# A change to a kernel

A Trainium2 kernel in raw Bass. Each change is traced through the code before it is run; then its result is given, and at the end why.

## The inputs

From the reference program:

~~~python
D_MODEL = 2048
BATCH = 1
SEQ = 256
DEPTH = 2
EXPAND = 2
D_INNER = EXPAND * D_MODEL
CONV_K = 4
EPS = 1e-6
LRU_WIDTH = D_INNER // 2
LRU_BLOCKS = 16
LRU_BLOCK = LRU_WIDTH // LRU_BLOCKS
LRU_C = 8.0
MLSTM_WIDTH = D_INNER - LRU_WIDTH
MLSTM_HEADS = 4
MLSTM_DV = MLSTM_WIDTH // MLSTM_HEADS
MLSTM_DQK = MLSTM_DV // 2
MLSTM_CHUNK = 64
MLSTM_GATE_IN = MLSTM_HEADS * (2 * MLSTM_DQK + MLSTM_DV)
EVEN_IN = LRU_WIDTH + MLSTM_WIDTH + D_INNER
SSD_HEADDIM = 64
SSD_HEADS = D_INNER // SSD_HEADDIM
SSD_GROUPS = 8
SSD_HPG = SSD_HEADS // SSD_GROUPS
SSD_STATE = 128
SSD_CHUNK = 128
SSD_CONV_DIM = D_INNER + 2 * SSD_GROUPS * SSD_STATE
SSD_IN = D_INNER + SSD_CONV_DIM + SSD_HEADS
N_EVEN = (DEPTH + 1) // 2
N_ODD = DEPTH // 2
DEPTH_2 = 1
D_SSM = 1024
SSM_GROUP = 16
N_SSM_GROUPS = D_SSM // SSM_GROUP
SSM_STATE = 64
SSM_DT_MIN = 1e-3
SSM_DT_MAX = 1e-1
GLA_HEADS = 4
GLA_DK = 128
GLA_DV = 256
GLA_GATE_RANK = 16
GLA_GATE_NORM = 16.0
GLA_CHUNK = 32
DIFF_HEADS = 4
def setup_inputs(seed=0):
    out = dict(first_inputs(seed))
    for name, value in second_inputs(seed + 1).items():
        if name != "x":
            out[name + "_2"] = value
    return out
def setup_inputs(seed=0):
    import zlib
    import numpy as np
    out = dict(_drawn_inputs(seed))
    spreads = {}
    factors = {'e_lru_ba': 8.0, 'e_lru_bx': 6.327, 'diff_lam_q1_2': 3.238}
    for name, (base, spread) in spreads.items():
        noise = np.random.default_rng([zlib.crc32(name.encode()), seed]).standard_normal(out[name].shape)
        drawn = base * np.exp(spread * noise) if base else spread * noise
        out[name] = __import__('jax').numpy.asarray(drawn.astype(out[name].dtype))
    for name, factor in factors.items():
        out[name] = (out[name] * factor).astype(out[name].dtype)
    return out
~~~

## The kernel

This version passes the check below. Parts that the changes do not touch are left out, as marked.

~~~python
from collections import namedtuple
from contextlib import ExitStack
import numpy as np
from concourse import mybir
F32 = mybir.dt.float32
F32R = mybir.dt.float32r
ACT = mybir.ActivationFunctionType
ALU = mybir.AluOpType
AX = mybir.AxisListType.X
MUL, ADD, SUB, MAX, MIN = ALU.mult, ALU.add, ALU.subtract, ALU.max, ALU.min
UB = 8
NB = 7
# ... lines 13 to 39 left out
Tile = namedtuple("Tile", "kind args w c width x form")
Part = namedtuple("Part", "tile ks first last")
Go = namedtuple("Go", "chain args")
End = namedtuple("End", "chain args")
Now = namedtuple("Now", "step args")
# ... lines 45 to 52 stand in the diff
    return Tile(kind, args, w, c, width, x, form)
def whole(t, kt):
    return Part(t, list(range(kt)), True, True)
GATES = [(n, 0) for n in range(6)] + [(n, 1) for n in range(6)] + [(n, c) for n in range(6, 16) for c in range(2)]
SLOT = {g: i % 4 for i, g in enumerate(GATES)}
def gb(n):
    return whole(tile("gb", (n,), "gla_w_br_2", 128 * n, "gos"), 8)
def db(n):
    return whole(tile("db", (n,), "diff_w_br_2", 128 * n, "dos"), 8)
def plan():
    p = []
    first = [tile("xm", (0, j), "e_w_in", 2048 + 128 * j) for j in range(4)]
    p.append(Now("norm0", (0,)))
    for k in range(16):
        if k < 15:
            p.append(Now("norm0", (k + 1,)))
        if k == 15:
            p.append(Now("consts", ()))
            p.append(Now("nend", (0,)))
        for t in first:
            p.append(Part(t, [k], k == 0, k == 15))
    for h in range(5):
# ... lines 75 to 77 left out
        if h > 0:
            g = h - 1
            if h == 4:
                p.append(End("xm", (3, 3)))
# ... lines 82 to 89 left out
    p += [End("q", (3, 1)), End("k", (3, 1))] + [End("v", (3, j)) for j in range(4)] + [End("o", (3, 3))]
    p.append(Go("gates", ()))
    for j in range(16):
        p.append(whole(tile("z", (j,), "e_w_in", 6144 + 128 * j), 16))
    p += [End("z", (15,)), End("gates", ())]
    p += [Now("lru0", ()), Go("lruc", ()), Go("heads", ())]
    for q in range(9):
        if q < 8:
            p.append(whole(tile("xl", (2 * q,), "e_w_in", 128 * (2 * q)), 16))
        if q:
# ... lines 100 to 102 left out
            p.append(Go("tail", (q - 1,)))
        if q < 8:
# ... lines 105 to 107 left out
            if q:
                p.append(End("tail", (q - 1,)))
    p += [End("heads", ()), Now("x1", ())]
    p += out_proj("eo", "e_w_out", list(range(16, 32)) + list(range(14)), [14, 15], "ys1", [End("tail", (7,))])
    p.append(Now("st1", ()))
    dt = tile("dt", (), "o_w_in", 10240, width=64)
    p += [Part(dt, list(range(15)), True, False), Now("nend", (1,)), Part(dt, [15], False, True), Go("dts", ())]
    for g in range(8):
# ... lines 116 to 118 left out
        if g == 0:
            p.append(End("dts", ()))
        if g == 7:
            p.append(Now("x2", ()))
        for j in range(4):
            p.append(whole(tile("zs", (g, j), "o_w_in", 512 * g + 128 * j), 16))
            if j == 0:
# ... lines 126 to 140 stand in the diff
            p.append(Go("dec", (h,)))
        if h % 2 == 0:
            p.append(whole(tile("gv", (h // 2,), "w_in_2", 2048 + 512 * (h // 2), form="t", width=512), 16))
        p.append(whole(tile("gq", (h,), "w_in_2", 1024 + 128 * h), 16))
        p.append(whole(tile("gk", (h,), "w_in_2", 1536 + 128 * h), 16))
        for j in range(2):
            p.append(whole(tile("gr", (h, j), "w_in_2", 3072 + 256 * h + 128 * j), 16))
        if h == 0:
            p += [End("decs", ()), Go("dec", (0,))]
        p.append(End("dec", (h,)))
        if h > 1:
            p.append(End("gla", (h - 2,)))
        p.append(Go("gla", (h,)))
    p.append(Go("lam", ()))
    for h in range(4):
        if h % 2 == 0:
            p.append(whole(tile("dv", (h // 2,), "w_in_2", 6160 + 512 * (h // 2), form="t", width=512), 16))
        for j in range(2):
            p.append(whole(tile("dq", (h, j), "w_in_2", 4112 + 256 * h + 128 * j), 16))
        for j in range(2):
            p.append(whole(tile("dq", (h, 2 + j), "w_in_2", 5136 + 256 * h + 128 * j), 16))
        if h == 0:
            p += [End("gla", (2,)), End("lam", ()), Now("dbl", ())]
        elif h == 1:
            p.append(End("gla", (3,)))
        else:
            p.append(End("diff", (h - 2,)))
        p.append(Go("diff", (h,)))
    for n, c in GATES:
        p.append(whole(tile("g12", (n, c), "w_in_2", 7184 + 2048 * (c + 1) + 128 * n), 16))
        if (n, c) == (5, 0):
            p += [gb(4), gb(5), End("diff", (2,)), End("diff", (3,))]
        elif (n, c) in ((1, 0), (3, 0)):
            p += [gb(n - 1), gb(n)]
        elif (n, c) in ((1, 1), (3, 1), (5, 1)):
            p += [db(n - 1), db(n)]
        elif n > 5 and n % 2 and c:
            p += [gb(n - 1), gb(n), db(n - 1), db(n)]
    for n in range(16):
# ... lines 180 to 188 stand in the diff
    for i in range(43):
        if i:
            p.append(whole(tile("up", (i, 0), "ffn_w_up_2", 128 * i, form="w"), 16))
        p.append(whole(tile("up", (i, 1), "ffn_w_up_2", 5504 + 128 * i, form="w"), 16))
    dn = [tile("dn", (n,), "ffn_w_down_2", 128 * n, "hs", form="w") for n in range(16)]
    p += [Part(dn[n], list(range(42)), True, False) for n in range(2)] + [End("up", (42, 1))]
    p += [Part(dn[n], [42], False, True) for n in range(2)] + [whole(dn[n], 43) for n in range(2, 16)]
    p += [End("dn", (15,)), Now("last", ())]
    return p
def out_proj(kind, w, early, late, x, between):
    t = [tile(kind, (n,), w, 128 * n, x, form="w") for n in range(16)]
    p = [Part(t[n], early, True, False) for n in range(4)] + between
    p += [Part(t[n], late, False, True) for n in range(4)]
    p += [Part(t[n], early + late, True, True) for n in range(4, 16)]
    return p
# ... lines 204 to 216 left out
NUNITS = -(-len(ORDER) // UB)
assert len(ORDER) % UB == 0
# ... lines 219 to 257 left out
class Lane:
    def __init__(self, e, sem, marks):
        self.e, self.sem, self.n, self.marks, self.met = e, sem, 0, marks, {}
    def one(self, *names):
        self.n += 1
        for name in names:
            self.marks[name] = (self.sem, self.n)
        return self.sem, 1
    def note(self, name):
        self.marks[name] = (self.sem, self.n)
# ... lines 268 to 270 left out
    def wait_ge(self, sem, n):
        if self.met.get(sem.name, 0) < n:
            self.met[sem.name] = n
            self.e.wait_ge(sem, n)
# ... lines 275 to 279 left out
class Map:
    def __init__(self, nc, base, end):
        self.nc, self.at, self.end = nc, base, end
    def __call__(self, name, cols, dt=F32, rows=128):
        t = self.nc.alloc_sbuf_tensor_at(name, [rows, cols], dt, offset=self.at)
        self.at += (cols * 4 + 31) // 32 * 32
        assert self.at <= self.end, (name, self.at, self.end)
        return t[:, :]
def v3(ap, a):
    return ap.rearrange("p (a b) -> p a b", a=a)
def flat(ap):
    return ap.rearrange("p a b -> p (a b)")
def build(nc, args, out, scratch, sums):
    ctx = ExitStack()
    with ctx:
# ... lines 295 to 316 left out
        m = Map(nc, w1 + 5120, end)
        X0 = v3(m("X0", 16 * 256), 16)
        m = Map(nc, R0, end)
# ... lines 320 to 322 left out
        m = Map(nc, w1, end)
# ... lines 324 to 327 left out
        m = Map(nc, w1, end)
# ... lines 329 to 332 left out
        m = Map(nc, top_at, end)
        RC = m("RC", 512, rows=4)
        AT = m("AT", 8)
        m = Map(nc, w1, end)
# ... lines 337 to 346 left out
        m = Map(nc, m.at, top_at)
# ... lines 348 to 352 left out
        SPT = [m(f"SPt{i}", 16) for i in range(3)]
        m = Map(nc, XT, end)
        m.at += 2048
# ... lines 356 to 361 stand in the diff
        CSX, DTR = ZB[0:64, 0, :], ZB[0:64, 1, :]
        XDT = v3(m("XDT", 1024), 2)
        CBm = m("CBm", 384)
# ... lines 365 to 369 left out
        m = Map(nc, XT + 2048, end)
# ... lines 371 to 375 left out
        m = Map(nc, R0, end)
        GOS = v3(m("GOS", 8 * 512, F32R), 8)
        r1 = m.at
        m = Map(nc, R0 + 4096, r1)
        GX, GY, CUM = m("GX", 1024), m("GY", 1024), m("CUM", 1024)
        m = Map(nc, r1, end)
        PSM = v3(m("PSM", 16 * 256), 16)
        DOS = v3(m("DOS", 8 * 512, F32R), 8)
        r2 = m.at
        MS = v3(Map(nc, R0, end)("MS", 16 * 512, F32R), 16)
# ... lines 386 to 397 stand in the diff
        BX = [v3(m(f"BX{i}", 512), 2) for i in range(2)]
        BS = [v3(m(f"BS{i}", 512), 2) for i in range(2)]
        PT = m("PT", 256)
# ... lines 401 to 409 stand in the diff
        GR = [v3(m(f"GR{i}", 512), 2) for i in range(2)]
        GVT = [v3(m("GVT0", 1024), 2), v3(DBI, 2)]
        GE1s = [m("GE10", 256), GE11]
# ... lines 413 to 420 left out
        MAG = P1[2]
        OB = v3(m("OB", 512), 2)
        m = Map(nc, r1, r2)
# ... lines 424 to 428 left out
        DST, LQ, DNW = P1[0][:, 0:16], P1[0][:, 16:24], P1[0][:, 24:26]
        SG = DQ0
        VB = v3(flat(DVT0), 4)
        m = Map(nc, R0, XT)
# ... lines 433 to 440 left out
        raw_in = [sem(f"raw_in{i}") for i in range(NB)]
        csb_in = [sem(f"csb_in{i}") for i in range(NCSB)]
        loads = ["cst", "cv", "cs", "wif", "x1", "st1", "x2", "st2", "b1", "b2", "c1", "c2", "wg", "db", "x3"]
# ... lines 444 to 450 stand in the diff
            return marks[name if name in marks else name[0]] if counted else (sp_none, 0)
        def bank(*user):
            return PS[where[user]] if counted else PS[0]
# ... lines 454 to 459 left out
            return FW[:, k:k + 1] if L == 2 else cv(["e_norm", "o_norm", "", "norm_ffn"][L], k)
        ident, ones = cs("ident"), cs("ones")
        LAYER = {"e_w_in": 0, "o_w_in": 1, "w_in_2": 2, "ffn_w_up_2": 3}
# ... lines 463 to 478 stand in the diff
                where[user] = b
                return PS[b]
            def mm(dst, l, r, start=True, stop=True):
                return pe.e.matmul(dst, l, r, start=start, stop=stop, skip_group_check=True)
            def moving(t, k):
# ... lines 484 to 486 left out
                if t.x == "xc":
                    pe.wait_ge(*at("xc", t.args[0]))
                    return XCS[t.args[0] % 2][:, k, :]
                if t.x == "xm":
                    pe.wait_ge(*at("xmr", t.args[0]))
                    return XMS[t.args[0] % 2][:, k, :]
                if t.x == "lru":
                    pe.wait_ge(*at("xll", t.args[0]))
                    return YS1[:, t.args[0], :]
# ... lines 496 to 498 left out
                if t.x == "ys2":
                    pe.wait_ge(*at("y2", k // 4))
# ... lines 501 to 552 left out
            def nend(L):
                pe.wait_ge(*at("cs"))
                pe.wait_ge(*at("sq", L, 15))
                mm(take("side", "nsum", L)[:, 0:256], ones, RSB).then_inc(*pe.one(("nsum", L)))
                if L == 2:
                    pe.wait_ge(*at("sq1", L, 15))
                    mm(take("side", "nsum1", L)[:, 0:256], ones, RS1).then_inc(*pe.one(("nsum1", L)))
# ... lines 560 to 595 left out
            def heads(s):
                h, s = divmod(s, 16)
                Q, K, VT = QKV[h]
                if s == 0:
                    b0 = take("side", "at0", h)
                    pe.wait_ge(*at("rc"))
                    mm(b0, ident[0:4, h:h + 1].to_broadcast([4, 128]), RC).then_inc(*pe.one(("at0", h)))
# ... lines 603 to 607 left out
                    mm(b1[:, 256:384], K[:, 1, 128:256], Q[:, 1, 128:256], False, True).then_inc(*pe.one(("at1", h)))
# ... lines 609 to 633 left out
            def ssd(g, s):
# ... lines 635 to 666 left out
            def rst():
                b = take("side", "rst")
                pe.wait_ge(*at("rs", 2))
                mm(b[:, 0:1], RSB[0:1, 0:128], ones[0:1, 0:1])
                mm(b[:, 1:2], RSB[0:1, 128:256], ones[0:1, 0:1]).then_inc(*pe.one(("rst0",)))
            def ring3():
                rings.update(main=[0, 1, 2], side=[3, 4, 5, 6], y=[7])
            def ring4():
                rings.update(main=[0, 1, 2, 3], side=[4, 5, 6, 7], y=[])
            def s5(s):
                for m, r in s5_pairs(s):
                    ft = m // 2
                    pair = [(n, slice(32 * (n % 4), 32 * (n % 4) + 32)) for n in (2 * m, 2 * m + 1)]
                    if r == 0:
# ... lines 681 to 687 left out
                        x.then_inc(*pe.one(("bu", 2 * m), ("bu", 2 * m + 1)))
                    if r == 10:
# ... lines 690 to 693 left out
                        pe.wait_ge(*at("cc"))
# ... lines 695 to 698 left out
            def decs(s):
                if s == 3:
                    pe.wait_ge(*at("wg"))
                    pe.wait_ge(*at("alr"))
                    for i in range(2):
                        b = take("side", "dec", i)
                        mm(b[:, 0:256], WG[:, 256 * i:256 * i + 128], ALR)
                        mm(b[:, 256:512], WG[:, 256 * i + 128:256 * i + 256], ALR).then_inc(*pe.one(("dec", i)))
            def gla(h, s):
                hv, v_, GE1 = h % 2, GVT[h // 2], GE1s[h % 2]
                if s == 3:
# ... lines 710 to 716 left out
                    i.then_inc(*pe.one(("gs", h)))
# ... lines 718 to 725 left out
                if s == 12:
# ... lines 727 to 736 left out
                    i.then_inc(*pe.one(("go", h)))
                if s == 18:
                    kept.discard(holder_of("go", h))
                if s == 16:
# ... lines 741 to 743 left out
                    mm(b[:, 0:256], ones, SQ[:, 0, 256:512], False, True).then_inc(*pe.one(("gn", h)))
            def lam(s):
                if s == 2:
                    b = take("side", "lam")
                    pe.wait_ge(*at("lq"))
                    mm(b[:, 0:2], ones, LQ[:, 0:2]).then_inc(*pe.one(("lam",)))
            def diff(h, s):
# ... lines 751 to 763 left out
                if s == 9:
# ... lines 765 to 772 left out
                    i.then_inc(*pe.one(("do", h)))
                if s == 15:
                    kept.discard(holder_of("do", h))
                if s == 13:
# ... lines 777 to 779 left out
                    mm(b[:, 0:256], ones, SQ[:, 0, 256:512], False, True).then_inc(*pe.one(("dnm", h)))
            def last():
                pe.wait_ge(*at("sq", 4, 15))
                mm(take("side", "nsum", 4)[:, 0:256], ones, RSB).then_inc(*pe.one(("nsum", 4)))
# ... lines 784 to 787 left out
        def scalar(e):
# ... lines 789 to 801 left out
            def square(key, n, acc, slot, x, scale=1.0):
                if n == 0:
                    fn(acc, x, ACT.Square, (*key, 0), scale=scale)
                else:
                    if n > 2:
                        act.wait_ge(*at(key[0][:-1], key[1], n - 2))
# ... lines 808 to 816 left out
            def project(L, kind, n):
                act.wait_ge(*at("xa", L, n))
# ... lines 819 to 963 left out
            def ssd(g, s):
# ... lines 965 to 974 left out
                if s == 13:
                    act.wait_ge(*at("yz", g))
                    for w in range(2):
                        fn(SQ[:, w, :], flat(YB[:, 2 * w:2 * w + 2, :]), ACT.Square, ("ysqr", g))
# ... lines 979 to 983 left out
                    fn(YS2[:, 4 * g:4 * g + 4, 0:256], YB, ACT.Copy, ("y2h", g))
            def oo(n, s):
                project(2, "oo", n)
# ... lines 987 to 993 stand in the diff
                    fn(mag, mag, ACT.Exp, ("smg",))
                if s == 2:
                    act.wait_ge(*at("sth"))
                    fn(s1, th, ACT.Sin)
                    fn(c1, th, ACT.Sin, ("ssin",), scale=0.5)
            def gv(n, s):
                act.wait_ge(*at("tile", "gv", n))
                act.wait_ge(*at("rst"))
                fn(GVT[n][:, 0, :], bank("gv", n), ACT.Copy, ("free", "gv", n), scale=RST[:, 0:1])
                fn(GVT[n][:, 1, :], bank("gv", n, "b"), ACT.Copy, ("gvt", n), ("free", "gv", n, "b"), scale=RST[:, 1:2])
            def dv(n, s):
                act.wait_ge(*at("tile", "dv", n))
                fn(DVT[n][:, 0, :], bank("dv", n), ACT.Copy, ("free", "dv", n), scale=RST[:, 0:1])
                fn(DVT[n][:, 1, :], bank("dv", n, "b"), ACT.Copy, ("dvt", n), ("free", "dv", n, "b"), scale=RST[:, 1:2])
            def decs(s):
                if s == 4:
                    for h in range(4):
                        act.wait_ge(*at("dec", h // 2))
                        fn(GX[:, 256 * h:256 * h + 256], bank("dec", h // 2)[:, 256 * (h % 2):256 * (h % 2) + 256],
                           ACT.Identity, ("free", "dec", h // 2), bias=cv("gla_b", h))
# ... lines 1014 to 1018 left out
            def dec(h, s):
                GE1, DL, cum = GE1s[h % 2], DLs[h % 2], CUM[:, 256 * h:256 * h + 256]
                if s == 5:
                    act.wait_ge(*at("dcum", h))
                    if h > 1:
                        act.wait_ge(*at("go", h - 2))
                    if h:
                        act.wait_ge(*at("gs", h - 1))
# ... lines 1027 to 1030 left out
                    fn(DL.unsqueeze(2), lastc, ACT.Exp, ("decd", h), scale=1.0 / 16)
            def gla(h, s):
# ... lines 1033 to 1035 left out
                if s == 4:
                    act.wait_ge(*at("gs", h))
                    if h:
                        act.wait_ge(*at("kv", h - 1, 3))
                    b = bank("gs", h)
# ... lines 1041 to 1043 left out
                rms_tail(h, s - 13, "go", "gn", GOS, OB, "g")
            def rms_tail(h, s, bo, bn, OS, ob, key):
                if s == 0:
                    act.wait_ge(*at(bo, h))
                    fn(SQ[:, 0, :], bank(bo, h), ACT.Square, (key + "sqr", h))
                if s == 4:
                    act.wait_ge(*at(bn, h))
                    rsqrt(RS4, bank(bn, h)[:, 0:256], 256, (key + "rs", h), ("free", bn, h))
                if s == 5:
                    act.wait_ge(*at(key + "ob", h))
                    fn(OS[:, 2 * h:2 * h + 2, 0:256], ob, ACT.Copy, (key + "osh", h))
            def lam(s):
                if s == 3:
                    act.wait_ge(*at("lam"))
                    fn(LQ[:, 2:4], bank("lam")[:, 0:2], ACT.Exp, ("lexp",), ("free", "lam"))
            def diff(h, s):
# ... lines 1060 to 1066 left out
                if s == 7:
                    act.wait_ge(*at("dw", h))
                    if h:
                        act.wait_ge(*at("do", h - 1))
                    fn(WT, bank("dw", h)[:, 0:384], ACT.Copy, ("wt", h), ("free", "dw", h))
                rms_tail(h, s - 10, "do", "dnm", DOS, OBD, "d")
            def s5(s):
                for m, r in s5_pairs(s):
                    if r in (1, 2):
# ... lines 1076 to 1090 stand in the diff
                fn(SG[:, SLOT[n, c], :], SG[:, SLOT[n, c], :], ACT.Sigmoid, ("sg", n, c))
            def g0(n, s):
                act.wait_ge(*at("g0r", n))
                sl = SG[:, 2 * (n % 2), :]
                fn(sl, sl, ACT.Sigmoid, ("g0s", n))
            def gg(n, s):
                act.wait_ge(*at("tile", "gg", n))
                act.wait_ge(*(at("ggm", n - 2) if n > 1 else at("ydn", 15)))
                fn(SG[:, 2 * (n % 2) + 1, :], bank("gg", n)[:, 0:256], ACT.Sigmoid, ("ggs", n), ("free", "gg", n))
            def gl(n, s):
# ... lines 1101 to 1103 left out
            def wo(n, s):
                project(3, "wo", n)
# ... lines 1106 to 1124 left out
            def dn(n, s):
                act.wait_ge(*at("xd", n))
                square(("sqr", 4), n, RSB, 0, X[:, n, :])
# ... lines 1128 to 1138 left out
        def vector(e):
# ... lines 1140 to 1177 left out
            def evac(dst, L, *id_, more=(), rows=slice(0, 128)):
                dve.wait_ge(*at("tile", *id_))
                dve.wait_ge(*at("rs", L))
# ... lines 1181 to 1307 left out
            def heads(s):
# ... lines 1309 to 1316 left out
                if s == 3:
                    dve.wait_ge(*at("ebe", h))
                    dve.wait_ge(*at("at1", h))
# ... lines 1320 to 1340 left out
            def project(L, kind, n, load):
                dve.wait_ge(*at("tile", kind, n))
                dve.wait_ge(*at(load))
# ... lines 1344 to 1383 left out
            def ssd(g, s):
                XS_ = XV[g % 2][:, 2:6, :]
                if s == 0:
# ... lines 1387 to 1389 left out
                    for t in range(2):
                        dve.wait_ge(*at("xt", g, t))
                        d = DTT[:, 64 * t + 8 * g:64 * t + 8 * g + 8].unsqueeze(2).to_broadcast([128, 8, 64])
# ... lines 1393 to 1400 left out
                if s == 12:
# ... lines 1402 to 1404 left out
                    for n in range(2):
                        b = bank("yb", g, n)
                        for j in range(2):
                            q_ = 2 * n + j
                            stt(YB[:, q_, :], XS_[:, q_, :], cv("d_skip", 4 * g + q_), b[:, 256 * j:256 * j + 256],
                                MUL, ADD, ("free", "yb", g, n))
                    dve.wait_ge(*at("zsd_", g))
                    tt(YB, YB, ZB, MUL, ("yz", g))
# ... lines 1413 to 1416 left out
                if s == 20:
                    dve.wait_ge(*at("y2h", g))
                    rest(YS2[:, 4 * g:4 * g + 4, :], YB, ("y2", g))
            def oo(n, s):
                project(2, "oo", n, "x2")
            def nend2():
# ... lines 1423 to 1427 left out
                dve.wait_ge(*at("rs2"))
                tt(RSB, RSB, RS1, MUL, ("rs", 2))
            def rst():
# ... lines 1431 to 1436 stand in the diff
                lr, dt, mag, th, r, s1, c1, den, fr_, fi_ = P1
                li = cv("a_im", 0, 32)
                if s == 0:
# ... lines 1440 to 1445 left out
                if s == 1:
                    ts(c1, r, -6.28125, None, MUL, None)
                    tt(th, th, c1, ADD)
# ... lines 1449 to 1451 left out
                if s == 3:
                    dve.wait_ge(*at("ssin"))
                    tt(c1, c1, c1, MUL)
                    ts(c1, c1, -2.0, 1.0, MUL, ADD)
                    copy(PW[:, 0, 0, :], c1)
                    copy(PW[:, 1, 0, :], s1)
                if s in (3, 4):
                    for l in ((1, 2, 3), (4, 5, 6, 7))[s - 3]:
                        c_, s_ = PW[:, 0, l - 1, :], PW[:, 1, l - 1, :]
                        tt(den, s_, s_, MUL)
                        tt(fr_, c_, c_, MUL)
                        tt(PW[:, 0, l, :], fr_, den, SUB)
                        stt(PW[:, 1, l, :], s_, 2.0, c_, MUL, MUL, ("pw",))
                if s == 5:
                    dve.wait_ge(*at("smg"))
                    tt(fr_, mag, c1, MUL)
                    ts(fr_, fr_, -1.0, None, ADD, None)
                    tt(fi_, mag, s1, MUL)
                    tt(c1, lr, lr, MUL)
                    tt(den, li, li, MUL)
                    tt(den, den, c1, ADD)
                    recip(den, den)
                    tt(c1, fr_, lr, MUL)
                    tt(s1, fi_, li, MUL)
                    tt(r, c1, s1, ADD)
                    tt(c1, fi_, lr, MUL)
                    tt(s1, fr_, li, MUL)
# ... lines 1479 to 1497 stand in the diff
            def gq(h, s):
                evac(GQ[h % 2], 2, "gq", h, more=[("gqd", h)])
            def gk(h, s):
                evac(GK[h % 2], 2, "gk", h, more=[("gkd", h)])
            def gr(h, j, s):
                evac(GR[h % 2][:, j, :], 2, "gr", h, j, more=[("grd", h, j)])
            def decs(s):
# ... lines 1505 to 1511 left out
            def dec(h, s):
                if s == 4:
                    if h:
                        dve.wait_ge(*at("gs", h - 1))
                    c3 = CUM[:, 256 * h:256 * h + 256].rearrange("p (a b) -> p a b", a=8)
                    tt(GE3.rearrange("p (a b) -> p a b", a=8), c3[:, :, 31:32].to_broadcast([128, 8, 32]), c3, SUB,
                       ("dcum", h))
            def gla(h, s):
# ... lines 1520 to 1525 left out
                if s == 5:
                    dve.wait_ge(*at("ktm", h))
                    if h:
                        dve.wait_ge(*at("go", h - 1))
                    tt(SC, v3(bank("gs", h)[:, 256:512], 2), cs("gmask").unsqueeze(1).to_broadcast([128, 2, 128]), MUL,
                       ("free", "gs", h))
# ... lines 1532 to 1543 left out
            def rms_tail(h, s, bo, w, OS, ob, by, key):
                if s == 5:
                    dve.wait_ge(*at(key + "rs", h))
# ... lines 1547 to 1550 left out
                    if by is not None:
                        dve.wait_ge(*at(key + "rs", h))
                        tt(ob, ob, by, MUL, (key + "ob", h))
                if s == 6:
                    dve.wait_ge(*at(key + "osh", h))
                    rest(OS[:, 2 * h:2 * h + 2, :], ob, (key + "os", h))
            def lam(s):
# ... lines 1558 to 1565 left out
            def dq(h, j, s):
# ... lines 1567 to 1569 left out
            def diff(h, s):
                if s == 1:
                    bias = DBI[:, 256 * h:256 * h + 256]
                    dve.wait_ge(*at("db"))
# ... lines 1574 to 1589 left out
                rms_tail(h, s - 10, "do", lambda j: DNW[:, j:j + 1], DOS, OBD, None, "d")
            def s5(s):
                for m, r in s5_pairs(s):
                    n = 2 * m + {2: 0, 3: 1, 4: 0, 5: 1, 7: 0, 8: 1}.get(r, 0)
                    x, y = BX[n % 2], BS[n % 2]
                    c2 = TB[:, m % 2, 0, n % 2, :].unsqueeze(1).to_broadcast([128, 2, 256])
                    if r in (2, 3):
                        dve.wait_ge(*at("bx", n))
                        dve.wait_ge(*at("tb", m))
                        tt(x, x, c2, MUL)
                    if r in (4, 5):
                        dve.wait_ge(*at("bsm", n))
                        tt(x, x, y, ADD)
                        mg = MAG[:, n:n + 1].to_broadcast([128, 256])
                        for c in range(2):
                            scan(y[:, c, :], mg, x[:, c, :], 0.0, MUL, ADD, ("scn", n))
                    if r in (7, 8):
                        dve.wait_ge(*at("bss", n))
                        tt(y, y, c2, MUL, ("hhc", n))
                        tt(y[:, 0, :], y[:, 0, :], x[:, 0, :], SUB)
                        tt(y[:, 1, :], y[:, 1, :], x[:, 1, :], ADD, ("hh", n))
                    if r == 12 and m % 2:
                        ft = m // 2
# ... lines 1613 to 1619 stand in the diff
                if n == 0 and c == 0:
                    dve.wait_ge(*at("ds", 2, 1))
                evac(SG[:, SLOT[n, c], :], 2, "g12", n, c, more=[("sgr", n, c)])
            def gb(n, s):
                dve.wait_ge(*at("tile", "gb", n))
                dve.wait_ge(*at("sg", n, 0))
                if n == 4:
                    dve.wait_ge(*at("do", 3))
                tt(PSM[:, n, :], bank("gb", n)[:, 0:256], SG[:, SLOT[n, 0], :], MUL, ("free", "gb", n))
            def db(n, s):
                if n == 0:
                    dve.wait_ge(*at("do", 1))
                dve.wait_ge(*at("tile", "db", n))
                dve.wait_ge(*at("sg", n, 1))
                tt(VB[:, n % 2, :], bank("db", n)[:, 0:256], SG[:, SLOT[n, 1], :], MUL, ("free", "db", n))
                tt(PSM[:, n, :], PSM[:, n, :], VB[:, n % 2, :], ADD, ("ydn", n))
            def g0(n, s):
                evac(SG[:, 2 * (n % 2), :], 2, "g0", n, more=[("g0r", n)])
            def gg(n, s):
# ... lines 1639 to 1642 left out
            def gl(n, s):
                if s == 0:
                    dve.wait_ge(*at("tile", "gl", n))
                    if n > 1:
                        dve.wait_ge(*at("msh", n - 2))
                    tt(VB[:, n % 2, :], bank("gl", n)[:, 0:256], SG[:, 2 * (n % 2), :], MUL, ("free", "gl", n))
# ... lines 1649 to 1652 left out
            def wo(n, s):
                project(3, "wo", n, "x3")
            def ffn0():
                dve.wait_ge(*at("rs", 3))
# ... lines 1657 to 1682 left out
            def last():
                dve.wait_ge(*at("rs", 4))
# ... lines 1685 to 1695 left out
        def gpsimd(e):
# ... lines 1697 to 1716 left out
            def heads(s):
                h, s = divmod(s, 16)
# ... lines 1719 to 1721 left out
            def ssd(g, s):
# ... lines 1723 to 1725 left out
            def rotate(tb, n, l, tiles, *names):
                d = 1 << l
                c, s_ = [PW[:, i, l, tiles].unsqueeze(2).to_broadcast([128, n, d]) for i in range(2)]
# ... lines 1729 to 1733 left out
                tt(tb[:, 1, :, y], tb[:, 0, :, x], s_, MUL)
                tt(t, tb[:, 1, :, x], c, MUL)
                tt(tb[:, 1, :, y], tb[:, 1, :, y], t, ADD, *names)
# ... lines 1737 to 1747 stand in the diff
                        if m > 1:
                            pool.wait_ge(*at("hhc", 2 * m - 3))
                        pool.wait_ge(*pool.last)
                        pool.e.tensor_copy(tb[:, :, :, 0:16], PB[:, :, 2 * m:2 * m + 2, :]).then_inc(*pool.one())
                    rotate(tb, 2, {0: 4, 1: 5, 2: 6, 4: 7}[r], slice(2 * m, 2 * m + 2), ("tb", m))
                for m, r in s5_pairs(s):
                    n = 2 * m + {2: 0, 3: 1, 5: 0, 6: 1}.get(r, 0)
                    x, y = BX[n % 2], BS[n % 2]
                    ss = TB[:, m % 2, 1, n % 2, :]
                    if r in (2, 3):
                        pool.wait_ge(*at("bx", n))
                        tt(y, y, ss.unsqueeze(1).to_broadcast([128, 2, 256]), MUL, ("bsm", n))
# ... lines 1760 to 1763 left out
            walk(lambda t, k, a, b: None, lambda u: None, {
                "norm0": lambda k: squares(0, k), "eo": lambda n, s: squares(1, n), "oo": lambda n, s: squares(2, n),
                "wo": lambda n, s: squares(3, n), "dn": lambda n, s: squares(4, n), "heads": heads, "ssd": ssd,
                "s5": s5})
        def sync(e):
            sp = Lane(e, sp_none, marks)
            def load(dst, src, name):
                sp.e.dma_start(dst, src).then_inc(dma_in[name], 16)
            def raw(w):
                if w < NUNITS:
                    sp.e.dma_start(RAW[:, w % NB, :], args["w"][w]).then_inc(raw_in[w % NB], 16)
            def unit(u):
                if u:
                    sp.wait_ge(*at("used", u - 1))
                    raw(u - 1 + NB)
            def x0(q):
                load(X0[:, 4 * q:4 * q + 4, :], args["x"][:, 4 * q:4 * q + 4, :], f"x0{q}")
            def x1():
                sp.wait_ge(*at("ysh", 3))
                load(X, args["x"], "x1")
            def st1():
                sp.wait_ge(*at("xa", 1, 15))
                load(scratch, X, "st1")
            def csb(h):
                if h < 64:
                    sp.e.dma_start(CSB[h % NCSB], sums[h:h + 1, :].to_broadcast([128, 256])).then_inc(csb_in[h % NCSB], 16)
            def dts(s):
                if s == 4:
                    sp.wait_ge(*at("csx"))
                    load(sums, CSX, "cst")
                if s == 7:
                    sp.wait_ge(*at("cst"))
                    sp.wait_ge(*at("st1"))
                    for h in range(NCSB):
                        csb(h)
            def ssd(g, s):
                if 1 <= s <= 8:
                    e_ = s - 1
                    sp.wait_ge(*at("csr", g, e_))
                    csb(8 * g + e_ + NCSB)
            def x2():
                sp.wait_ge(*at("st1"))
                sp.wait_ge(*at("free", "yb", 6, 1))
# ... lines 1807 to 1822 stand in the diff
                load(DBI, args["dbias"], "db")
            def x3():
                sp.wait_ge(*at("zsd"))
                sp.wait_ge(*at("st2"))
                load(X, scratch, "x3")
            def last():
                for i in range(4):
                    sp.wait_ge(*at("fin", i))
                    sp.e.dma_start(out[:, 4 * i:4 * i + 4, :], X[:, 4 * i:4 * i + 4, :]).then_inc(out_done, 16)
                sp.wait_ge(out_done, 64)
            load(CV, args["vec"], "cv")
# ... lines 1834 to 1837 left out
            load(CS, args["shp"], "cs")
# ... lines 1839 to 1845 left out
            load(WIF, args["w_if"], "wif")
            walk(lambda t, k, a, b: None, unit, {
                "x1": x1, "st1": st1, "dts": dts, "ssd": ssd, "x2": x2, "s5l": s5l, "st2": st2, "wg": wg, "dbl": dbl, "x3": x3, "last": last})
# ... lines 1849 to 1852 left out
        block.tensor(tensor)
        block.scalar(scalar)
        block.vector(vector)
# ... lines 1856 to 1862 stand in the diff
    v = np.zeros((128, NVEC), np.float32)
    def put(name, a):
        v[:a.shape[0], VOFF[name]:VOFF[name] + a.shape[1]] = a
    for name, key in [("e_norm", "e_norm"), ("conv_l_w", "e_conv_l_w"), ("conv_l_b", "e_conv_l_b"),
# ... lines 1867 to 1873 left out
        put(name, cols(I[key], 0))
# ... lines 1875 to 1931 left out
_SHAPES = {"x": (128, 16, 256), "vec": (128, NVEC), "shp": (128, NSHP), "dbias": (128, 1024),
           "w_if": (128, 32, 36), "w_gate": (16, 512), "w": (NUNITS, 128, UB * 128),
           "b_re": (128, 8, 128), "b_im": (128, 8, 128), "c_re": (128, 32, 32), "c_im": (128, 32, 32)}
def program(nc):
    args = {n: nc.dram_tensor(f"in_{n}", s, F32, kind="ExternalInput").ap() for n, s in _SHAPES.items()}
    out = nc.dram_tensor("out_0", (128, 16, 256), F32, kind="ExternalOutput").ap()
    scratch = nc.dram_tensor("scratch_0", (128, 16, 256), F32).ap()
# ... lines 1939 to 1949 left out
~~~

## The check

Each version is built for the chip and then run in the instruction-level simulator with its race detector on. The run must end, and the outputs must be finite and agree with the reference within bounds. A version can fail by a data race, a semaphore race, a deadlock, NaN or inf, wrong values, a read of memory that it has not written, or a refusal by the build. The simulator fills memory that was never written with NaN and refuses most reads of bytes that still belong to an earlier tile.

## Change 1, to the kernel above

~~~diff
--- before.py
+++ after.py
@@ -45,8 +45,8 @@
 STEPS = {
     "xm": 2, "q": 3, "k": 3, "v": 3, "o": 1, "gates": 7, "z": 2, "lruc": 3, "xl": 2, "zl": 1, "ra": 1, "ix": 1,
     "tail": 6, "heads": 64, "eo": 1, "dt": 1, "dts": 9, "xv": 1, "zs": 1, "ssd": 21, "oo": 1, "nx": 4,
-    "s5c": 7, "u": 1, "al": 1, "gv": 1, "gq": 1, "gk": 1, "gr": 1, "decs": 9, "dec": 6, "gla": 20, "lam": 5,
-    "dv": 1, "dq": 1, "diff": 17, "g12": 1, "gb": 1, "db": 1, "g0": 1, "gg": 1, "gl": 2, "s5": 178, "wo": 1,
+    "s5c": 8, "u": 1, "al": 1, "gv": 1, "gq": 1, "gk": 1, "gr": 1, "decs": 9, "dec": 6, "gla": 20, "lam": 5,
+    "dv": 1, "dq": 1, "diff": 17, "g12": 1, "gb": 1, "db": 1, "g0": 1, "gg": 1, "gl": 2, "s5": 208, "wo": 1,
     "up": 8, "dn": 1,
 }
 def tile(kind, args, w, c, x="xn", width=128, form="f"):
@@ -126,15 +126,16 @@
                 p.append(Go("ssd", (g,)))
             if j == 1 and g:
                 p.append(End("ssd", (g - 1,)))
-    p += out_proj("oo", "o_w_out", list(range(28)), list(range(28, 32)), "ys2", [End("ssd", (7,))])
+    oo = out_proj("oo", "o_w_out", list(range(28)), list(range(28, 32)), "ys2", [End("ssd", (7,)), Now("s5l", ())])
+    p += oo[:12] + [Now("st2", (0,)), Go("s5c", ())] + oo[12:16] + [Now("st2", (1,))] + oo[16:20] + [Now("st2", (2,))]
+    p += oo[20:]
     u = [tile("u", (j,), "w_in_2", 128 * j) for j in range(8)]
     p += [Part(u[0], list(range(15)), True, False), Now("nend", (2,)), Now("nend2", ()), Part(u[0], [15], False, True)]
-    p += [Now("s5l", ()), Go("nx", ()), Go("s5c", ())]
+    p += [Now("st2", (3,)), Now("wg", ()), Now("ring3", ()), Go("s5", ())]
     for j in range(1, 8):
         if j == 2:
-            p += [End("nx", ()), Now("st2", ()), Now("rst", ())]
+            p.append(Now("rst", ()))
         p.append(whole(u[j], 16))
-    p += [End("s5c", ()), Now("ring3", ()), Now("wg", ()), Go("s5", ())]
     p += [whole(tile("al", (), "w_in_2", 4096, width=16), 16), Go("decs", ())]
     for h in range(4):
         if h:
@@ -180,9 +181,11 @@
         p.append(whole(tile("g0", (n,), "w_in_2", 7184 + 128 * n), 16))
         if n == 0:
             p += [End("s5", ()), Now("x3", ())]
+        if n == 4:
+            p.append(Go("nx", ()))
         p.append(whole(tile("gg", (n,), "ssm_w_glu_2", 2048 + 128 * n, "zs"), 8))
         p.append(whole(tile("gl", (n,), "ssm_w_glu_2", 128 * n, "zs"), 8))
-    p.append(Now("ring4", ()))
+    p += [End("nx", ()), Now("ring4", ())]
     p += out_proj("wo", "w_out_2", list(range(14)), [14, 15], "ms", [])
     up0 = tile("up", (0, 0), "ffn_w_up_2", 0, form="w")
     p += [Part(up0, list(range(15)), True, False), Now("nend", (3,)), Now("ffn0", ()), Part(up0, [15], False, True)]
@@ -356,6 +359,7 @@
         X = v3(m("X", 16 * 256), 16)
         m = Map(nc, R0, end)
         YS2 = v3(m("YS2", 32 * 512, F32R), 32)
+        ys2_end = m.at
         CST = m("CST", 128)
         DTT = m("DTT", 128)
         ZB = v3(m("ZB2", 4 * 256), 4)
@@ -386,12 +390,13 @@
         DQ0 = v3(m("DQ0", 4 * 256), 4)
         DVT0 = v3(m("DVT0", 1024), 2)
         DBI = m("DBI", 1024)
-        P1 = [m(f"P1{i}", 32) for i in range(10)]
-        PW = m("PW", 2 * 8 * 32).rearrange("p (c l a) -> p c l a", c=2, l=8)
         ZS = v3(Map(nc, m.at, end)("ZS", 8 * 512, F32R), 8)
         TB = m("TB", 2 * 2 * 2 * 256).rearrange("p (s c a b) -> p s c a b", s=2, c=2, a=2)
         BR = v3(m("BR", 8 * 128), 8)
         BI = v3(m("BI", 8 * 128), 8)
+        P1 = [m(f"P1{i}", 32) for i in range(10)]
+        PW = m("PW", 2 * 8 * 32).rearrange("p (c l a) -> p c l a", c=2, l=8)
+        c0 = m.at
         CR = v3(m("CR", 32 * 32), 32)
         CI = v3(m("CI", 32 * 32), 32)
         US = v3(m("US", 8 * 256), 8)
@@ -401,9 +406,9 @@
         RS4 = m("RS4", 256)
         GE11 = m("GE11", 256)
         PB = m("PB", 2 * 32 * 16).rearrange("p (c n a) -> p c n a", c=2, n=32)
-        m = Map(nc, r1, r2)
-        CRR, CIR = v3(m("CRR", 1024), 32), v3(m("CIR", 1024), 32)
-        C1, C2 = v3(m("C1", 1024), 32), v3(m("C2", 1024), 32)
+        m = Map(nc, ys2_end, c0)
+        CRR, CIR, C1 = [v3(m(n, 1024), 32) for n in ("CRR", "CIR", "C1")]
+        C2 = flat(US)[:, 0:1024].rearrange("p (a b) -> p a b", a=32)
         m = Map(nc, r1, r2)
         GQ = [m(f"GQ{i}", 256) for i in range(2)]
         GK = [m(f"GK{i}", 256) for i in range(2)]
@@ -444,7 +449,7 @@
         loads += [f"x0{q}" for q in range(4)]
         dma_in = {n: sem(f"in_{n}") for n in loads}
         out_done = sem("out_done")
-        marks = {n: (s, 16) for n, s in dma_in.items()}
+        marks = {n: (s, 64 if n == "st2" else 16) for n, s in dma_in.items()}
         where = {}
         counted = []
         def at(*name):
@@ -463,16 +468,16 @@
         def tensor(e):
             pe = Lane(e, pe_done, marks)
             rings = {"main": [0, 1, 2, 3], "side": [4, 5, 6, 7], "y": []}
-            turn = {"main": 0, "side": 0, "y": 0}
-            holder, kept = {}, set()
-            blk = [0]
+            holder, kept, due = {}, set(), {}
+            blk, taken = [0], [0]
+            hold = {"gs": 2, "at1": 3, "gn": 2, "dnm": 2, "go": 6, "do": 6, "yb": 9}
             gates_n = [0]
             def take(ring, *user):
-                ids = rings[ring]
-                while ids[turn[ring] % len(ids)] in kept:
-                    turn[ring] += 1
-                b = ids[turn[ring] % len(ids)]
-                turn[ring] += 1
+                free = [b for b in rings[ring] if b not in kept]
+                b = min(free, key=lambda b: due.get(b, (-1, b - 8))[ring == "main":])
+                taken[0] += 1
+                n = hold.get(user[0], 1) + (user[0] == "bu" and user[1] % 2)
+                due[b] = (blk[0] // UB + n, taken[0])
                 if b in holder:
                     pe.wait_ge(*at("free", *holder[b]))
                 holder[b] = user
@@ -987,7 +992,7 @@
             def s5c(s):
                 lr, dt, mag, th, r, s1, c1, den, fr_, fi_ = P1
                 if s == 0:
-                    act.wait_ge(*at("tile", "u", 0))
+                    act.wait_ge(*at("y2", 7))
                     fn(dt, cv("log_dt", 0, 32), ACT.Exp, ("sdt",))
                 if s == 1:
                     act.wait_ge(*at("smag"))
@@ -1076,15 +1081,16 @@
                         n = 2 * m + r - 1
                         b, i = bank("bu", n), n % 2
                         act.wait_ge(*at("bu", n))
+                        act.wait_ge(*at("st2"))
                         if n > 1:
                             act.wait_ge(*at("sy", n - 2))
                         fn(BX[i], v3(b, 2), ACT.Copy)
                         fn(BS[i][:, 0, :], b[:, 256:512], ACT.Copy)
                         fn(BS[i][:, 1, :], b[:, 0:256], ACT.Copy, ("bx", n), ("free", "bu", n), scale=-1.0)
-                if s == 173:
+                if s == 203:
                     act.wait_ge(*at("usd", 7))
                     fn(US, US, ACT.Gelu_apprx_tanh, ("gelu",))
-                if s == 175:
+                if s == 205:
                     fn(ZS[:, :, 0:256], US, ACT.Copy, ("zsh",))
             def g12(n, c, s):
                 act.wait_ge(*at("sgr", n, c))
@@ -1431,6 +1437,7 @@
                 dve.wait_ge(*at("rst0"))
                 copy(RST, bank("rst")[:, 0:2], ("rst",), ("free", "rst"))
             def nx(s):
+                dve.wait_ge(*at("x3"))
                 for k in range(4 * s, 4 * s + 4):
                     stt(X[:, k, :], X[:, k, :], cv("final_norm", k), RS1, MUL, MUL, ("nx", s))
             def s5c(s):
@@ -1479,19 +1486,18 @@
                     tt(c1, c1, s1, SUB)
                     tt(fr_, r, den, MUL)
                     tt(fi_, c1, den, MUL)
+                frb, fib = [x.unsqueeze(2).to_broadcast([128, 32, 32]) for x in (fr_, fi_)]
                 if s == 6:
                     dve.wait_ge(*at("c1"))
                     dve.wait_ge(*at("c2"))
-                    frb, fib = [x.unsqueeze(2).to_broadcast([128, 32, 32]) for x in (fr_, fi_)]
                     tt(C1, CRR, frb, MUL)
                     tt(C2, CIR, fib, MUL)
                     tt(CR, C1, C2, SUB)
+                if s == 7:
                     tt(C1, CRR, fib, MUL)
                     tt(C2, CIR, frb, MUL)
                     stt(CI, C1, -1.0, C2, MUL, SUB, ("cc",))
             def u(j, s):
-                if j == 2:
-                    dve.wait_ge(*at("st2"))
                 evac(US[:, j, :], 2, "u", j, more=[("us", j)])
             def al(s):
                 evac(ALR, 2, "al", more=[("alr",)], rows=slice(0, 16))
@@ -1613,7 +1619,7 @@
                         dve.wait_ge(*at("sy", 2 * m + 1))
                         stt(US[:, ft, :], US[:, ft, :], cv("ssm_d", ft), bank("sy", ft)[:, 0:256], MUL, ADD, ("usd", ft),
                             ("free", "sy", ft))
-                if s == 177:
+                if s == 207:
                     dve.wait_ge(*at("zsh"))
                     rest(ZS, US, ("zsd",))
             def g12(n, c, s):
@@ -1737,11 +1743,13 @@
             def s5(s):
                 if s == 0:
                     pool.wait_ge(*at("pw"))
+                    pool.wait_ge(*at("st2"))
+                    pool.wait_ge(*at("rs", 2))
                     fill(PB[:, 0, :, 0:1], 1.0)
                     fill(PB[:, 1, :, 0:1], 0.0)
                 if s < 4:
                     rotate(PB, 32, s, slice(0, 32))
-                m, r = divmod(s - 4, 10)
+                m, r = divmod(s - 4, 12)
                 if s >= 4 and m < 16 and r in (0, 1, 2, 4):
                     tb = TB[:, m % 2]
                     if r == 0:
@@ -1807,16 +1815,17 @@
                 sp.wait_ge(*at("xvc", 7))
                 load(X, scratch, "x2")
             def s5l():
+                sp.wait_ge(*at("yz", 7))
+                load(CRR, args["c_re"], "c1")
+                load(CIR, args["c_im"], "c2")
+            def st2(q):
+                sp.wait_ge(*at("xa", 2, 4 * q + 3))
+                load(scratch[:, 4 * q:4 * q + 4, :], X[:, 4 * q:4 * q + 4, :], "st2")
+            def wg():
                 sp.wait_ge(*at("rs", 2))
+                sp.wait_ge(*at("cc"))
                 load(BR, args["b_re"], "b1")
                 load(BI, args["b_im"], "b2")
-                load(CRR, args["c_re"], "c1")
-                load(CIR, args["c_im"], "c2")
-            def st2():
-                sp.wait_ge(*at("nx", 3))
-                load(scratch, X, "st2")
-            def wg():
-                sp.wait_ge(*at("cc"))
                 load(WG, args["w_gate"], "wg")
             def dbl():
                 sp.wait_ge(*at("go", 3))
@@ -1856,7 +1865,7 @@
         block.gpsimd(gpsimd)
         block.sync(sync)
 def s5_pairs(s):
-    return [(m, s - 9 - 10 * m) for m in range(16) if 0 <= s - 9 - 10 * m < 13]
+    return [(m, s - 9 - 12 * m) for m in range(16) if 0 <= s - 9 - 12 * m < 13]
 def cols(a, n):
     return np.ascontiguousarray(np.asarray(a, np.float32).reshape(-1, 128).T)
 def vectors(I):
~~~

### Trace

1. The diff, in order.
   - `STEPS`: s5c 7→8, s5 178→208.
   - Plan: `s5l`, `s5c` and the first three `st2(q)` move into the `oo` projection, the fourth behind u0's last part. `ring3`, `wg` and `Go s5` move before u1. `nx` moves after `x3`, at gate tile 4.
   - Map: `ys2_end` is new; P1 and PW move behind BI, shifting ZS, TB, BR, BI down; CRR, CIR, C1 go to `ys2_end`..`c0`; C2 goes onto `flat(US)[:, 0:1024]`.
   - The `st2` mark becomes 64.
   - `take` picks PSUM banks by `due` and `hold`.
   - ACT: s5c waits y2 7, BX waits st2, gelu steps move. DVE: nx waits x3, s5c splits, u loses its st2 wait. Pool: PB waits st2 and rs 2, spacing becomes 12. Sync: `s5l`, `st2(q)`, `wg` change.

2. Addresses, in bytes from R0. GOS ends at 16384, PSM at 32768, DOS at 49152 (r2). DQ0, DVT0 and DBI end at 61440. After the change TB is 61440–69632, BR to 73728, BI to 77824, P1 to 79104, PW to 81152 (c0). CR and CI end at 89344, US at 97536, BX at 101632, BS at 105728, PT at 106752, RS4 at 107776, GE11 at 108800, PB at 112896. The moved P1 and PW total 3328 bytes on both sides, so CR onward does not move. ZS (16384 bytes) covers exactly TB, BR, BI and still misses P1, so MAG survives it.

3. YS2 is 65536 bytes, so `ys2_end` = 65536. CRR is 65536–69632, CIR to 73728, C1 to 77824, below c0 = 81152; the map's assert holds. C1 ends exactly where P1 begins.

4. Does the CRR/CIR load overwrite live SSD data? CST, DTT, ZB, XDT lie at 65536–74752. The load waits `at("yz", 7)`, and yz is `tt(YB, YB, ZB, MUL, ...)`, the last printed reader of ZB, after the yb banks that consume XDT. DVE writes C1 after its own y2 7. ACT writes P1 only after `act.wait_ge(*at("y2", 7))`. The loads reach only 73728. Closed for the printed buffers; lines 365–369 are left out.

5. Can BR/BI land on C1 or CIR in use? `wg` has `sp.wait_ge(*at("cc"))`, and cc is the last `stt` of step 7, which reads C1 and C2. Step 7's own writes of C1 and C2 follow step 6's `tt(CR, C1, C2, SUB)` on the same engine. `frb, fib` now stand outside the `if`, so both steps have them. Pool writes TB after waiting rs 2. `nend2` writes rs 2 on DVE after all oo tiles, about 40 units after s5c starts with 8 steps, so CRR and the YS2 tail are dead.

6. Four st2 DMAs share a semaphore. The Trainium skill's DMA page warns that an intermediate count does not say which DMA landed. Every wait uses the mark 64 = 4×16, which needs all four, so no wait can be met by a subset. st2(0) waits xa 2,3; st2(3) waits xa 2,15. The old contents of scratch were read by x2, which project 2 awaits.

7. Sync order: `oo[:12]` is 4 early parts, End, s5l, 4 late parts, tiles 4 and 5; xa 3 is reachable there. st2(1) follows tile 9 and needs xa 7, st2(2) follows tile 13 and needs xa 11. `wg` needs rs 2, whose matmul `nend(2)` precedes the last part of u0, and cc, which is earlier. With 7 units prefetched, no circular wait appears.

8. nx: the data is now saved raw, reloaded by x3, then multiplied by `final_norm` and RS1. `dve.wait_ge(*at("x3"))` covers the load, and `End("nx")` stands before the wo projection on DVE's order. RS1's address is in left-out lines; no printed line rewrites it after nend2.

9. The removed `if j == 2: dve.wait_ge(*at("st2"))`: could US now overwrite X while st2 reads it, and could C2 overwrite X during oo? X is at XT+2048, 16384 bytes, and XT is not printed. US row 2 begins at 91392 and row 3 at 92416. If j == 2 marked the first overlapping row, X would begin below 92416 and end by 108800, where PB starts, so X would not reach PB. If PB does overlap X's tail, X begins above 92416. The two readings disagree, and j == 2 is also exactly where the plan put `Now("st2")`. The printed lines show no certain overlap, but they do not exclude one.

10. Other overlays that relied on the removed wait: ACT waits st2 at BX (s = 10, first m), within the 14 units of u1..u7, hence before gv. DVE's BX product waits bx at s = 11, before gr. Pool waits st2 before PB. These cover the buffers behind US.

11. s5 timing: m = 15 has r = 12 at s = 9+180+12 = 201, below 203, 205, 207 and 208 steps. Pool's TB for m finishes at 12m+8, and DVE uses it at 12m+11 with a tb wait. Reuse still waits `hhc 2m-3`.

12. `take`: main picks the smallest `taken`, which is oldest-first; side picks the earliest due unit. Every reuse still executes `pe.wait_ge(*at("free", *holder[b]))`, and `kept` still excludes held banks. A bad order could only stall PE on a release needing later PE work. The holds given (go 6, do 6, at1 3, yb 9) steer away from long users. `free` cannot be empty while kept is smaller than the ring: ring3's side has four banks.

13. Weighing: semaphore counts, moved maps and step counts close. The riskiest access is the write of US and C2 beside X; its order would matter only under an overlap the printed lines do not establish, and C2 would then give a race or wrong values. A bank-choice stall is second. The forecast is a pass, with a data race as the main alternative.

Verdict before the run: it passes the check (chance of passing: 66 in 100).

### Result

The version passed the check. It also gave the right result on a Trainium2 chip.

## Why change 1 passed

A near version deadlocked:

~~~text
DeadlockException: Deadlock detected!
simulate(): machine quiescent with 42 timeline(s) still parked — deadlock:
  core 0 I-209: parked on SemWait { wait: SyncWait { sync_type: semaphore, id: 101, ant_name: Some("dve_done"), wait_mode: sem_ge_imm, wait_value: Some(33), wait_reg: None }, receive_overhead_ns: 29 }
  core 0 I-22499: parked on SemWait { wait: SyncWait { sync_type: semaphore, id: 100, ant_name: Some("pe_done"), wait_mode: sem_ge_imm, wait_value: Some(1), wait_reg: None }, receive_overhead_ns: 8 }
~~~

From that version to this one:

~~~diff
--- before.py
+++ after.py
@@ -475,5 +475,5 @@
             def take(ring, *user):
                 free = [b for b in rings[ring] if b not in kept]
-                b = min(free, key=lambda b: due.get(b, (-1, b))[ring == "main":])
+                b = min(free, key=lambda b: due.get(b, (-1, b - 8))[ring == "main":])
                 taken[0] += 1
                 n = hold.get(user[0], 1) + (user[0] == "bu" and user[1] % 2)
~~~

The most fragile printed place is the default in `take`: `due.get(b, (-1, b - 8))[ring == "main":]`. On main the key is the second element, and `taken[0]` is numbered from 1. Untouched banks 0 to 3 therefore rank -8 to -5, below every used bank, so the four interleaved `xm` tiles (`first`, one `Part` each per k) get four different banks.

The near version has `(-1, b)`. The first take gives bank 0 the number 1. At the second take bank 0 has key 1 and untouched bank 1 also has key 1; `min` keeps the first, bank 0. PE then executes `pe.wait_ge(*at("free", *holder[b]))` for tile `xm` (0, 0), whose remaining k parts, 1 to 15, come later in PE's own program. DVE's evacuation waits for that tile, so neither moves.

The message fits: one instruction is parked on `dve_done` at 33, likely PE's free wait, and another on `pe_done` at 1, so PE had not reached even its first increment. The rule comes from the code, confirmed by the message. `b - 8` is the only line that differs. The order of US and C2 against X rests on lines left out; the pass shows no race there.

The trace in hindsight. Pass forecast correctly, but step 12, which faces the real risk, closes it without running the first takes. Its "main picks the smallest `taken`" is false for untouched banks: they have no `taken`, and their keys are -8, -7, -6, -5. Only that default separates this version from the deadlock. The step did name the mechanism, a PE wait on a release needing later PE work, and step 13 ranked it second, behind the X overlap.

The byte sums, the 40 units, the 14 units and the `s5` steps recount correctly. Steps 4, 8 and 9 rested on left-out lines, step 9 also on guesses about where X lies. The pass settles those doubts for the simulator, and the chip run gave the right result.

To carry over. When a PSUM bank chooser changes from rotation to a computed key, run the first takes by hand, with the default for unused banks and ties in `min`, against tiles that accumulate interleaved.
